# A change to a kernel

A Trainium2 kernel in Tile. Each change is traced through the code before it is run; then its result is given, and at the end why.

## The inputs

From the reference program:

~~~python
D_MODEL = 1024
BATCH = 1
SEQ = 512
DEPTH = 1
CTX_LEN = 256
GRID_W = 64
M_HEADS = 4
M_WIDTH = D_MODEL
M_HEAD_DIM = M_WIDTH // M_HEADS
CHUNK = 64
H_WIDTH = D_MODEL
HY_ORDER = 2
HY_EMB = 33
HY_BANDS = (HY_EMB - 1) // 2
HY_FILTER_WIDTH = 64
DECAY_TARGET = 1e-2
FAST_DECAY_PCT = 0.3
SLOW_DECAY_PCT = 1.5
SHORT_CONV = 3
D_FF = ((8 * D_MODEL + 3 * 256 - 1) // (3 * 256)) * 256
EPS = 1e-6
NEG = -1e30
K_OFF = 0
V_OFF = M_WIDTH
G_OFF = 2 * M_WIDTH
Q_OFF = G_OFF + 4 * M_HEADS
O_OFF = Q_OFF + M_WIDTH
HY_OFF = O_OFF + M_WIDTH
MG_OFF = HY_OFF + 3 * H_WIDTH
N_IN = MG_OFF + 2 * D_MODEL
R_O = O_OFF - Q_OFF
R_HY = HY_OFF - Q_OFF
R_GM = MG_OFF - Q_OFF
R_GH = R_GM + D_MODEL
kernel_name = "hybrid_mlstm_hyena_diffusion_block"
~~~

The reference program's inputs, by name, type and shape:

~~~text
x: float32 [1, 512, 1024]
c: float32 [1, 1024]
ctx: float32 [1, 256, 1024]
c_ctx: float32 [1024]
w_ada: float32 [1, 1024, 6144]
b_ada: float32 [1, 6144]
norm1_g: float32 [1, 1024]
w_in: float32 [1, 1024, 9232]
b_in: float32 [1, 9232]
kq_conv_w: float32 [1, 3, 2048]
kq_conv_b: float32 [1, 2048]
m_norm_g: float32 [1, 1024]
hy_conv_w: float32 [1, 3, 3072]
hy_conv_b: float32 [1, 3072]
hy_w1: float32 [1, 33, 64]
hy_b1: float32 [1, 64]
hy_w2: float32 [1, 64, 64]
hy_b2: float32 [1, 64]
hy_w3: float32 [1, 64, 64]
hy_b3: float32 [1, 64]
hy_w4: float32 [1, 64, 4096]
hy_freq: float32 [1, 64]
hy_decay: float32 [1, 2, 2, 1024]
hy_skip: float32 [1, 2, 1024]
w_pm: float32 [1, 1024, 1024]
w_ph: float32 [1, 1024, 1024]
w_out: float32 [1, 1024, 1024]
norm2_g: float32 [1, 1024]
ffn_w1: float32 [1, 1024, 2816]
ffn_w3: float32 [1, 1024, 2816]
ffn_w2: float32 [1, 2816, 1024]
final_g: float32 [1024]
~~~

## The kernel

This version passes the check below. Parts that the changes do not touch are left out, as marked.

~~~python
import math
from contextlib import contextmanager
import numpy as np
import concourse.bass as bass
import concourse.tile as tile
from concourse import mybir
F32 = mybir.dt.float32
F32R = mybir.dt.float32r
AF = mybir.ActivationFunctionType
ALU = mybir.AluOpType
PSUM = bass.MemoryType.PSUM
DRAM = bass.MemoryType.DRAM
D = 1024
SEQ = 512
CTX = 256
ROW = 64
NH = 4
DH = 256
DFF = 2816
KT = D // 128
FT = DFF // 128
EPS = 1e-6
NEG = -1e30
EMB = 33
SCRATCH = 8192
FW = 64
OFF_K, OFF_V, OFF_G, OFF_Q = 0, 1024, 2048, 2064
OFF_O = OFF_Q + D
OFF_H = OFF_O + D
OFF_GM = OFF_H + 3 * D
OFF_GH = OFF_GM + D
TWO_PI_HI = 6.28125
TWO_PI_LO = 2.0 * math.pi - 6.28125
MAGIC = 12582912.0
PI_IN = 3.1415925
VECS = [("cc", (KT, 2)), ("negt", (4,)), ("bin", (64,)), ("convw", (40, 3)), ("convb", (40,)), ("bada", (48, 2)),
# ... lines 37 to 72 left out
def lay_out(inp):
    a = {k: np.asarray(v) for k, v in inp.items()}
    c = shape_constants()
    def feat(x):
        t = x.shape[0]
        return x.T.reshape(KT, 128, t).transpose(1, 0, 2)
    def cols(v):
        return v.reshape(-1, 128).T
    def ftiles(w):
        k, f = w.shape
        return w.reshape(k // 128, 128, f // 128, 128).transpose(2, 1, 0, 3)
# ... lines 84 to 108 left out
    c["convb"] = cols(np.concatenate([kqb, hb]))
    def two(w):
        r, k = w.shape
        o = np.zeros((2, r, 2, k), np.float32)
        o[0, :, 0] = o[1, :, 1] = w
        return o.reshape(2 * r, 2 * k)
# ... lines 115 to 127 left out
    c["w1"] = ftiles(a["ffn_w1"][0])
    c["w3"] = ftiles(a["ffn_w3"][0])
    c["w2"] = ftiles(a["ffn_w2"][0])
    c["vecs"] = np.concatenate([c.pop(k).reshape(128, -1) for k, _ in VECS], 1)
    net = np.zeros((128, 256 + 128 + 128 + 256 + 4), np.float32)
    at = 0
# ... lines 134 to 140 left out
def build(nc, tc, I, out, dbg=None):
    from contextlib import ExitStack
    st = ExitStack()
    def pool(name, bufs=1, space=None, **kw):
        if space is not None:
            kw["space"] = space
        return tc.tile_pool(name=name, bufs=bufs, **kw)
    P0 = st.enter_context(pool("p0"))
    PW = st.enter_context(pool("pw"))
    psG = st.enter_context(pool("psg", 4, PSUM))
    psH = st.enter_context(pool("psh", 4, PSUM))
    PD = st.enter_context(pool("pd", 1, DRAM))
    act, dve, pe, gp = nc.scalar, nc.vector, nc.tensor, nc.gpsimd
    dma = nc.sync.dma_start
    store = nc.gpsimd.dma_start
    uid = [0]
    PR = [0]
    BUFS = {"hb": 6, "K": 2, "cx2": 2, "wr": 4, "dx": 6, "dy": 6, "st": 3, "s2": 6, "big": 16, "uh": 2, "ul": 2, "hTh": 8, "hTl": 8, "wa": 4}
    HOME = {}
    def T(p, shape, dt=F32, tag=None, bufs=None):
        uid[0] += 1
        p = HOME.get(tag, p)
        bufs = BUFS.get(tag, bufs)
        kw = {} if bufs is None else {"bufs": bufs}
        nm = f"{tag or 't'}_{uid[0]}"
        return p.tile(list(shape), dt, tag=tag or nm, name=nm, **kw)
    tails = []
    NQ, XA, AH, AQ, W0 = 4, (False, False), (2, 2), 2, (3, 0)
    def place(p, *tags):
        for tag, shape in tags:
            T(p, shape, F32, tag, 1)
    def bank(p=None):
        return T(p or psH, [128, 512], F32, "bank")
    def dump(name, ap):
        if dbg is not None and name in dbg:
            dma(dbg[name], ap)
    def load(p, key, shape, tag=None, src=None):
        t = T(p, shape, F32, tag or key)
        dma(t[:], I[key] if src is None else src)
        return t
    def split(hi, lo, x):
        act.activation(hi, x, AF.Copy)
        dve.tensor_sub(lo, x, hi.bitcast(F32))
    def store_halves(x, hi, dst):
        act.activation(hi.bitcast(F32R), x, AF.Copy)
        dve.tensor_sub(x.bitcast(F32R), x, hi)
        store(dst[0], hi)
        store(dst[1], x)
    def load_halves(hi, lo, src):
        gp.dma_start(hi, src[0].bitcast(F32R))
        gp.dma_start(lo, src[1].bitcast(F32R))
    def both(t, *at):
        return [t[(slice(None), i) + at] for i in range(2)]
    def mm3(o, wh, wl, xh, xl, first, last):
        pe.matmul(o, wh, xh, start=first, stop=False)
        pe.matmul(o, wh, xl, start=False, stop=False)
        return pe.matmul(o, wl, xh, start=False, stop=last)
    WMAX = 1088
    def wsplit(src, shape):
        n = int(np.prod(shape[1:]))
        raw = T(PW, [128, WMAX], F32, "wr")
        hi = T(PW, [128, WMAX], F32R, "wh", 4)
        lo = T(PW, [128, WMAX], F32R, "wl", 4)
        def view(t):
            v = t[:, :n]
            return v if len(shape) == 2 else v.rearrange("p (a b) -> p a b", a=shape[1])
        with tc.high_priority(PR[0]):
            if isinstance(src, list):
                for s, sl in src:
                    dma(view(raw)[:, :, sl], s)
            else:
                dma(view(raw), src)
            split(hi[:, :n], lo[:, :n], raw[:, :n])
        return view(hi), view(lo)
# ... lines 215 to 217 left out
    vec, at = {}, 0
# ... lines 219 to 224 left out
    n1g, n2g, fing, mng = (vec[k] for k in ("n1g", "n2g", "fing", "mng"))
# ... lines 226 to 233 left out
    modT = T(P0, [128, 6, KT, 2], F32, "modT")
    silc = None
    FT_K, FT_Q, FT_O, FT_H, FT_GM, FT_GH = 0, 8, 16, 24, 48, 56
    CV_K, CV_Q, CV_H = 0, 8, 16
# ... lines 238 to 253 left out
    raws = []
    def ada_slots(p, half):
        def rows(tag, n=2):
            return [T(p, [128, 512], F32, tag)[:] for _ in range(n)]
        slots = [rows("hTh"), rows("hTh"), rows("hTl"), rows("hTl")]
# ... lines 259 to 267 left out
        return slots
    def ada_load(p, half, slots):
        units = {}
        for kp in range(KT // 2):
            for a in range(2):
                if half == 0 and (kp, a) == W0:
                    dma(raws[0][:, :1024].rearrange("p (a b) -> p a b", a=KT), I["win"][FT_Q])
                u = slots.pop(0)
                for b in range(2):
                    dma(u[b], I["wada1"][half, kp, a, :, 2 * b : 2 * b + 2].rearrange("p a b -> p (a b)"))
                    for kk in range(2):
                        units[2 * kp + kk, 2 * a + b] = u[b][:, 256 * kk : 256 * kk + 256]
        return units
    def ada_first(p, half, units, tag):
        ps = bank()
        for k in range(KT):
# ... lines 284 to 304 left out
        def wada(j):
            w = T(PW, [128, WMAX], F32, "wr")[:, :D]
            dma(w, I["wada"][j])
            return w
# ... lines 309 to 320 left out
    def ada_row():
        th = T(PW, [128, WMAX], F32, "wr")[:, :D]
        dma(crow[:], I["crow"].broadcast_to([128, D]))
        act.activation(th, crow[:], AF.Tanh, scale=0.5)
        dve.tensor_scalar_mul(crow[:], crow[:], 0.5)
        dve.scalar_tensor_tensor(crow[:], th, 1.0, crow[:], op0=ALU.add, op1=ALU.mult)
    def rms_bcast(sums, nblk, pbank, p, tag):
        v = T(PW, [128, 8], F32, "rv", 2)
        for i, c in enumerate(sums if isinstance(sums, list) else [sums]):
            dve.tensor_scalar(v[:, i : i + c.shape[-1]], c, 1.0 / D, EPS, op0=ALU.mult, op1=ALU.add)
        r = T(PW, [128, 8], F32, "rr", 2)
        gp.tensor_tensor(r[:, :nblk], v[:, :nblk], negh[:, :nblk], op=ALU.pow)
        for b in range(nblk):
            pe.matmul(pbank[:, 128 * b : 128 * b + 128], r[:, b : b + 1].broadcast_to([128, 128]), ident, start=True, stop=True)
    def sq_sums(acc, x, k, nblk, p, tag, ps=None):
        n = 128 * nblk
        if k == 0:
            act.activation(acc[:, :n], x, AF.Square)
        else:
            sq = T(p, [128, 512], F32, tag)
            act.activation(sq[:, :n], x, AF.Square)
            dve.tensor_add(acc[:, :n], acc[:, :n], sq[:, :n])
        if k == KT - 1:
            for b in range(nblk):
                pe.matmul(ps[:, b : b + 1], acc[:, 128 * b : 128 * b + 128], ones[:, 0:1], start=True, stop=True)
    def filter_network(p, net):
        zT, w1, w2 = net[: 2 * EMB, :256], net[: 2 * EMB, 256:384], net[:, 384:512]
        w3, vec = net[:, 512:768].rearrange("p (a b) -> p a b", a=2), net[:, 768:772]
        F = T(p, [128, 4, SEQ], F32, "hb")
# ... lines 350 to 375 left out
    def spectrum_load(p, o, c):
        dec, skip = spectrum_vectors(p, o, c)
        act.activation(dec[:], dec[:], AF.Abs)
        return dec, skip, wsplit(I["hw4"][o, c].rearrange("p f n -> p (f n)"), [128, 512])
    def spectrum_vectors(p, o, c):
        dec = T(p, [128, 512], F32, "fd", 1)
        dma(dec[:], I["hdec"][o, c].rearrange("a f n -> a (f n)").broadcast_to([128, 512]))
        skip = T(p, [1, 256], F32, "fs", 1)
        dma(skip[:], I["hskip"][o, c])
        return dec, skip
    def filter_spectrum(p, pk, stack, negt, tabs, o, c, loaded):
# ... lines 387 to 402 left out
        sh = T(p, [128, 2, 4, 256], F32R, "hb")
        sl = T(p, [128, 2, 4, 256], F32R, "hb")
# ... lines 405 to 407 left out
        def acc(o_, terms):
            for i, (t, s, r) in enumerate(terms):
                mm3(o_, th[:, t], tl[:, t], sh[:, s, r], sl[:, s, r], i == 0, i == len(terms) - 1)
        def cosr(r):
            return 2 * r
        def nsin(r):
            return 2 * r + 1
# ... lines 415 to 425 left out
        flat = ee[:].rearrange("p e r n -> p e (r n)")
# ... lines 427 to 431 left out
        K = T(pk, [128, 2, 4, 256], F32, "K")
# ... lines 433 to 436 left out
    def long_conv(p, uh, ul, K, tabs, inv, mid, lag):
        th, tl = tabs
        ih, il = inv
        F = [None] * 4
        ee = T(p, [128, 4, 2, 256], F32, "hb")
        flat = ee[:].rearrange("p e r n -> p e (r n)")
        for a, b in ((0, 2), (1, 3)):
            F = []
# ... lines 445 to 453 left out
        X = T(p, [128, 2, 4, 256], F32, "hb")
# ... lines 455 to 466 left out
        Y = T(p, [128, 2, 4, 256], F32, "hb")
        dve.tensor_sub(Y[:, 0], t1[:, 0], t1[:, 1])
        dve.tensor_add(Y[:, 1], t2[:, 0], t2[:, 1])
        PM = T(p, [128, 2, 2, 2, 256], F32, "hb")
        dve.tensor_add(PM[:, 0], Y[:, :, 0:2], Y[:, :, 2:4])
        dve.tensor_sub(PM[:, 1], Y[:, :, 0:2], Y[:, :, 2:4])
        G = T(p, [128, 4, 2, 256], F32, "hb")
        P_, R_ = PM[:, 0, :, 0], PM[:, 0, :, 1]
        M_, S_ = PM[:, 1, :, 0], PM[:, 1, :, 1]
# ... lines 476 to 483 left out
        for r in range(4):
            split(Gh[:, r], Gl[:, r], G[:, r])
        mid()
        ys = []
        with behind(lag):
            for q in range(2):
                y = bank()
                for r in (2 * q, 2 * q + 1):
                    o_ = y[:, 256 * (r % 2) : 256 * (r % 2) + 256]
                    for i in range(2):
                        mm3(o_, ih[:, 2 * r + i], il[:, 2 * r + i], Gh[:, r, i], Gl[:, r, i], i == 0, i == 1)
                ys.append(y)
        return ys
    def gemm(ps, wh, wl, xh, xl, n, ks=range(KT)):
        for k in ks:
            m = mm3(ps[:, :n], wh[:, k], wl[:, k], xh[k][:, :n], xl[k][:, :n], k == 0, k == KT - 1)
        tails.append(m.ins)
    def behind(lag=0):
        return tc.issue_after(tails[-1 - lag])
    def conv3_late(p, b, n, row, cv, tag):
        cb = T(p, [128, 512], F32, tag)
        act.activation(cb[:, :n], b, AF.Identity, bias=convb[:, cv : cv + 1], scale=convw[:, cv, 1:2])
        taps3(cb, b, n, row, cv)
        return cb
    def taps3(cb, pb, n, row, cv):
        c3 = cb[:, :n].rearrange("p (r t) -> p r t", t=row)
        p3 = pb[:, :n].rearrange("p (r t) -> p r t", t=row)
        w0, w2 = convw[:, cv, 0:1], convw[:, cv, 2:3]
        dve.scalar_tensor_tensor(c3[:, :, 1:], p3[:, :, :-1], w0, c3[:, :, 1:], op0=ALU.mult, op1=ALU.add)
        dve.scalar_tensor_tensor(c3[:, :, :-1], p3[:, :, 1:], w2, c3[:, :, :-1], op0=ALU.mult, op1=ALU.add)
    def conv3(p, ps, n, row, ft, cv, tag, keep=None):
        with tc.high_priority(PR[0]):
            pb = T(p, [128, 512], F32, tag)
            cb = T(p, [128, 512], F32, keep or tag)
            act.activation(cb[:, :n], ps[:, :n], AF.Identity, bias=convm["b"][:, cv : cv + 1], scale=convw[:, cv, 1:2])
            act.activation(pb[:, :n], ps[:, :n], AF.Identity, bias=bin_[:, ft : ft + 1])
            taps3(cb, pb, n, row, cv)
        return cb
    def hy_tile(p, hT, which, i, tag, keep=None):
        ft = FT_H + 8 * which + i
        wh, wl = wsplit(I["win"][ft], [128, KT, 128])
        ps = bank(psG)
        gemm(ps, wh, wl, hT[0], hT[1], SEQ)
        return conv3(p, ps, SEQ, ROW, ft, CV_H + 8 * which + i, tag, keep)
    def to_tokens(cv):
        ps = bank()
        v = cv[:].rearrange("p (m r) -> p r m", r=4)
        for r in range(4):
            pe.transpose(ps[:, 128 * r : 128 * r + 128], v[:, r], ident)
        return ps[:].rearrange("p (r n) -> p r n", r=4)
    Kd = T(PD, [128, 2, 4, 2, 4, 256], F32, "Kd")
    hhd = T(PD, [128, 2, KT, SEQ], F32, "hhd")
    gmd = T(PD, [128, 2, KT, SEQ], F32, "gmd")
    kd = T(PD, [128, KT, SEQ + CTX], F32, "kd")
    qd = T(PD, [128, KT, SEQ], F32, "qd")
    od = T(PD, [128, KT, SEQ], F32, "od")
    vd = T(PD, [128, NH, 6, 256], F32, "vd")
    hmd = T(PD, [128, 2, KT, SEQ], F32, "hmd")
    y2d = T(PD, [128, KT, SEQ], F32, "y2d")
    gates = T(P0, [128, 6, 16], F32, "gates")
    bgb = T(P0, [128, 16], F32, "bgb")
    dma(bgb[:], I["bg"].broadcast_to([128, 16]))
    NV = 258
    def v_weights(h):
        w = 272 if h == 0 else 256
        parts = []
        for kh in range(2):
            src = [(I["wv"][h, kh], slice(0, 256))]
            if h == 0:
                src.append((I["wg"][kh], slice(256, 272)))
            parts.append(wsplit(src, [128, 4, w]))
        return parts
    def v_head(p, h, parts):
        w = 272 if h == 0 else 256
        bvb = T(p, [128, 256], F32, "s2")
        dma(bvb[:], I["bv"][:, 256 * h : 256 * h + 256].broadcast_to([128, 256]))
        per = 1 if h == 0 else 2
        for b0 in range(0, 6, per):
            ps = bank(psG)
            for j in range(per):
                b = b0 + j
                src, tb = (hT, b) if b < 4 else (hcT, b - 4)
                tk = slice(128 * tb, 128 * tb + 128)
                o = ps[:, 256 * j : 256 * j + w]
                for k in range(KT):
                    wh, wl = (z[:, k % 4] for z in parts[k // 4])
                    xh, xl = src[0][k][:, tk], src[1][k][:, tk]
                    pe.matmul(o, xh, wh, start=bool(k == 0), stop=False)
                    pe.matmul(o, xh, wl, start=False, stop=False)
                    m = pe.matmul(o, xl, wh, start=False, stop=bool(k == KT - 1))
            tails.append(m.ins)
            with tc.high_priority(PR[0]):
                vf = T(p, [128, 2, 256], F32, "s2")
                dve.tensor_tensor(
                    vf[:, :per], ps[:, : 256 * per].rearrange("p (a b) -> p a b", a=per),
                    bvb[:].rearrange("p (a b) -> p a b", a=1).broadcast_to([128, per, 256]), op=ALU.add,
                )
                store(vd[:, h, b0 : b0 + per], vf[:, :per])
            if h == 0:
                dve.tensor_add(gates[:, b0], ps[:, 256:272], bgb[:])
    def silu2(p, c, n, dst):
        with tc.high_priority(PR[0]):
            th = T(p, [128, 512], F32, "s2")
            act.activation(th[:, :n], c[:, :n], AF.Tanh, scale=0.5)
            dve.scalar_tensor_tensor(th[:, :n], th[:, :n], 1.0, c[:, :n], op0=ALU.add, op1=ALU.mult)
            store(dst, th[:, :n])
    def k_tile(p, ft):
        wh, wl = wsplit(I["win"][ft], [128, KT, 128])
        ps, pc = bank(psG), bank(psG)
        gemm(ps, wh, wl, hT[0], hT[1], SEQ)
        gemm(pc, wh, wl, hcT[0], hcT[1], CTX)
        c = conv3(p, ps, SEQ, ROW, ft, CV_K + ft, "s2")
        silu2(p, c, SEQ, kd[:, ft, :SEQ])
        c = conv3(p, pc, CTX, CTX, ft, CV_K + ft, "s2")
        silu2(p, c, CTX, kd[:, ft, SEQ:])
    def q_tile(p, i):
        wh, wl = wsplit(I["win"][FT_Q + i], [128, KT, 128])
        ps = bank(psG)
        gemm(ps, wh, wl, hT[0], hT[1], SEQ)
        c = conv3(p, ps, SEQ, ROW, FT_Q + i, CV_Q + i, "s2")
        silu2(p, c, SEQ, qd[:, i])
    def q_late(p, i):
        c = conv3_late(p, qb[i], SEQ, ROW, CV_Q + i, "s2")
        silu2(p, c, SEQ, qd[:, i])
    def gate_tile(p, ft, dst, tag="s2"):
        wh, wl = wsplit(I["win"][ft], [128, KT, 128])
        ps = bank(psG)
        gemm(ps, wh, wl, hT[0], hT[1], SEQ)
        with tc.high_priority(PR[0]):
            g = T(p, [128, SEQ], F32, tag)
            act.activation(g[:], ps[:], AF.Tanh, bias=bhalf[:, ft : ft + 1], scale=0.5)
            store(dst, g[:])
    G = {}
    def gate_math(p):
        pack = T(p, [128, 2048], F32, "hb")
        used = [0]
        def S(n, tag, dt=F32):
            if dt != F32 or tag in ("ad", "ao", "ax", "em"):
                return T(P0, [128] + n, dt, tag)
            m = int(np.prod(n))
            v = pack[:, used[0] : used[0] + m]
            used[0] += m
            if len(n) > 1:
                nm = "abcd"[: len(n)]
                v = v.rearrange(f"p ({' '.join(nm)}) -> p {' '.join(nm)}", **{q: w for q, w in zip(nm, n)})
            return v
# ... lines 630 to 650 left out
        ps = bank()
        L = ps[:, 0:48].rearrange("p (b d h) -> p b d h", b=6, d=2)
# ... lines 653 to 659 left out
        LF, B = lb[:, 0], lb[:, 1]
# ... lines 661 to 696 left out
        pf = bank()
# ... lines 698 to 706 left out
        R = S([14, 2, 4], "rt")
# ... lines 708 to 740 left out
    def target_rows():
        rr = T(PM_, [128, 512], F32R, "rrow")
        gp.memset(rr[:].bitcast(F32), 0.0)
        for q, (g0, n) in enumerate(((0, 4), (4, 4), (8, 3), (11, 3))):
            pr = bank()
            for j in range(n):
                pe.transpose(pr[:16, 128 * j : 128 * j + 128], G["rhl"][:, g0 + j].bitcast(F32), ident)
            act.activation(rr[32 * q : 32 * q + 16, : 128 * n], pr[:16, : 128 * n], AF.Copy)
        G["rr"] = rr
    PIECE = (
# ... lines 751 to 753 left out
    def parts(dt=F32):
        return T(PM_, [128, 10, 128], dt, "dy"), T(PM_, [128, 8, 128], dt, "dx")
    def piece(w, d, s):
        t0, n, i, off = PIECE[d][s]
        return w[i][:, off : off + n]
    def decay(h, d):
        w = parts()
        rr = G["rr"]
        def rows(q, n, masked=False):
            ps = bank()
            s_ = sel[:, 8 * q + 4 * d + h : 8 * q + 4 * d + h + 1].broadcast_to([128, 128])
            pe.matmul(ps[:, :n], s_, rr[:, :n], start=True, stop=not masked)
            if masked:
                pe.matmul(ps[:, :n], identr[:], mask[:, d : d + 1].broadcast_to([128, 4, 128]), start=False, stop=True)
            return ps
        def put(s, b0, n, ps, c0, bias):
            act.activation(
                piece(w, d, s)[:, b0 : b0 + n], ps[:, c0 : c0 + 128 * n].rearrange("p (a b) -> p a b", a=n), AF.Exp, bias=bias
            )
# ... lines 773 to 781 left out
        for s, ps, c0 in ((o[0], p1, 0), (o[1], p2, 0), (o[2], p2, 256)):
            put(s, 1 if d == 0 else 0, PIECE[d][s][1] - 1, ps, c0, G["ao"][:, d, s, h : h + 1])
        return w
    def staged(src, n, hi, lo, a=None):
        t = T(PW, [128, WMAX], F32, "wr")[:, :n]
        if a:
            t = t.rearrange("p (a b) -> p a b", a=a)
        dma(t, src)
        split(hi, lo, t)
    def load_head(h):
        kh, kl = (T(PT, [128, 2048], F32R, "K")[:, :1536].rearrange("p (a b) -> p a b", a=2) for _ in range(2))
        qh, ql = T(PT, [128, 2, SEQ], F32R, "uh"), T(PT, [128, 2, SEQ], F32R, "ul")
        staged(qd[:, 2 * h : 2 * h + 2], 2 * SEQ, qh[:], ql[:], 2)
        if h == 0:
            fill(next(cf))
        for i in range(2):
            staged(kd[:, 2 * h + i], SEQ + CTX, kh[:, i], kl[:, i])
        return (qh, ql), (kh, kl)
    weighed, valued = [], []
    def load_values(h):
        Vh, Vl = T(PM_, [128, 6, NV], F32R, "vh"), T(PM_, [128, 6, NV], F32R, "vl")
        gp.memset(Vh[:, :, 256:257].bitcast(F32), 1.0)
        gp.memset(Vh[:, :, 257:258].bitcast(F32), 0.0)
        gp.memset(Vl[:, :, 256:258].bitcast(F32), 0.0)
        n0 = len(nc.cur_bb.bb.instructions)
        for b, n in ((0, 4), (4, 2)):
            staged(vd[:, h, b : b + n], 256 * n, Vh[:, b : b + n, :256], Vl[:, b : b + n, :256], n)
        valued[:] = last_of(nc.cur_bb.bb.instructions[n0:])
        return Vh, Vl
    def last_of(traced):
        ends = {i.engine: i for i in traced if i.engine in (nc.vector.engine, nc.scalar.engine)}
        return list(ends.values())
    @contextmanager
    def issued_behind(ends):
        with ExitStack() as stack:
            for i in ends:
                stack.enter_context(tc.issue_after(i))
            yield
# ... lines 820 to 832 left out
    def halves(Dm):
        wh, wl = parts(F32R), parts(F32R)
        for i in (1, 0):
            split(wh[i][:], wl[i][:], Dm[i][:])
        return wh, wl
    def values(h, d, W, V, den, hs):
        (wh, wl), (Vh, Vl) = W, V
# ... lines 840 to 855 left out
    def head_norm(hs):
        for t in range(4):
            stt = T(PM_, [128, 6], F32, "bst", 2)
            mv = T(PM_, [128, 2], F32, "mv", 2)
            rs = T(PM_, [128, 1], F32, "rs", 2)
            dve.bn_stats(out=stt[:], in_=hs[:, t])
            dve.bn_aggr(out=mv[:], in_=stt[:])
            dve.tensor_scalar_add(rs[:], mv[:, 1:2], EPS)
            gp.tensor_tensor(rs[:], rs[:], negh[:, :1], op=ALU.pow)
            dve.tensor_scalar(hs[:, t], hs[:, t], mv[:, 0:1], rs[:], op0=ALU.subtract, op1=ALU.mult)
    def head_gate(h):
        o = [T(PM_, [128, SEQ], F32, "s2") for _ in range(2)]
        for i in range(2):
            dma(o[i][:], od[:, 2 * h + i])
        return o
    def head_out(h, hs, o, keep=False):
        kept = []
        pt = [bank(), bank()]
        for t in range(4):
            for i in range(2):
                pe.transpose(pt[i][:, 128 * t : 128 * t + 128], hs[:, t, 128 * i : 128 * i + 128], ident)
        for i in range(2):
            hg = T(PM_, [128, 512], F32, "s2")
            act.activation(hg[:], pt[i][:], AF.Copy, scale=mngh[:, 2 * h + i : 2 * h + i + 1])
            dve.scalar_tensor_tensor(hg[:], o[i][:], 1.0, hg[:], op0=ALU.add, op1=ALU.mult)
            if keep:
                kept.append(hg)
            else:
                store_halves(hg[:], o[i][:], both(hmd, 2 * h + i))
        return kept
    P1 = ExitStack()
    PT = st.enter_context(pool("pt"))
    HOME.update({t: PT for t in ("hTh", "hTl", "K", "uh", "ul", "s2")})
    amod = T(P0, [128, KT, 2], F32, "amod")
    PH = P1.enter_context(pool("ph"))
# ... lines 891 to 896 left out
    fl = T(PH, [128, 10, 128], F32R, "dfl", 1)
    def tables(key, hi, lo, n):
        for j in range(0, n, 8):
            m = min(8, n - j)
            raw = T(PW, [128, WMAX], F32, "wr")
            v = raw[:, : 128 * m].rearrange("p (a b) -> p a b", a=m)
            dma(v, I[key][:, j : j + m])
            split(hi[:, j : j + m], lo[:, j : j + m], v)
    def spectrum(o, c, loaded=None):
        return filter_spectrum(PH, PH, stack, negt, (fh, fl), o, c, loaded or spectrum_load(PH, o, c))
    xt, cxt = [], []
# ... lines 908 to 922 left out
    slots = [ada_slots(PH, i) for i in range(2)]
    units = [ada_load(PH, 0, slots[0])]
    ada = ada_first(PH, 0, units[0], "s2")
    def ahead(n):
        for _ in range(n):
            m = next(ada)
        return m
# ... lines 930 to 939 left out
    early = []
    def early_split(i):
        raw, *hl = [
            v[:, :1024].rearrange("p (a b) -> p a b", a=KT) for v in (raws[i], T(PW, [128, WMAX], F32R, "wh", 4), T(PW, [128, WMAX], F32R, "wl", 4))
        ]
        first = act.activation(hl[0], raw, AF.Copy).ins
        early.append(hl)
        yield first
        dve.tensor_sub(hl[1], raw, hl[0].bitcast(F32))
# ... lines 949 to 963 left out
    hT = ([], [])
    def modulate(x, hi, lo, k, i, on_act):
        a_, b_ = amod[:, k, i : i + 1], modT[:, 0, k, i : i + 1]
        high = act.activation(hi, x, AF.Identity, bias=b_, scale=a_).ins
        t = x if on_act else T(PH, [128, 512], F32, "s2")[:, : x.shape[-1]]
        if on_act:
            act.activation(t, x, AF.Identity, bias=b_, scale=a_)
        else:
            dve.tensor_scalar(t, x, a_, b_, op0=ALU.mult, op1=ALU.add)
        return high, dve.tensor_sub(lo, t, hi.bitcast(F32)).ins
    def modulated(p):
        for k in range(4 * p, 4 * p + 4):
            for i, t in enumerate(("hTh", "hTl")):
                hT[i].append(T(PT, [128, SEQ], F32R, t))
            low = modulate(xt[k], hT[0][k][:], hT[1][k][:], k, 0, XA[p])
        return low
    def part(i, p):
        gemm(qps[i], *early[i], *hT, SEQ, range(4 * p, 4 * p + 4))
        if p:
            act.activation(qb[i], qps[i][:], AF.Identity, bias=bin_[:, FT_Q + i : FT_Q + i + 1])
# ... lines 984 to 1029 left out
    def fetch(o, c):
        K = T(PH, [128, 2, 4, 256], F32, "K")
        dma(K[:], Kd[:, o, c])
        return K
    later = ada_later(0, 3 * KT)
    def background():
        next(later, None)
    open_spectrum = []
    def next_spectrum(between=None):
        if open_spectrum:
            with behind():
                list(open_spectrum.pop())
        if between:
            between(PH)
        if sp:
            open_spectrum.append(spectrum(*sp.pop(0)))
            next(open_spectrum[0])
            next(open_spectrum[0])
# ... lines 1048 to 1061 left out
    CF = (1, 1, 0, 1, 1, 1, 1)
# ... lines 1063 to 1065 left out
        fills.append(lambda i=i: gate_tile(PH, FT_O + i, od[:, i]))
# ... lines 1067 to 1069 left out
    def fill(n):
        for _ in range(n):
            if fills:
                fills.pop(0)()
# ... lines 1074 to 1076 left out
        def finish(which, i, cv):
            sl = slice(128 * i, 128 * i + 128)
            with behind():
                tk = to_tokens(cv)
            if which == 0:
                split(u[0][:, :, sl], u[1][:, :, sl], tk)
            else:
                act.activation(g1[:, :, sl], tk, AF.Copy)
# ... lines 1085 to 1087 left out
                cv = hy_tile(PH, hT, which, 2 * c + i, "s2")
# ... lines 1089 to 1098 left out
        def mid0():
            fill(BF[c][0])
            x2.extend(hy_tile(PH, hT, 2, 2 * c + i, "s2", "cx2") for i in range(2))
        def mid1():
            ahead.append(signal(c + 1) if c < 3 else None)
            fill(BF[c][1])
# ... lines 1105 to 1131 left out
    PMS = ExitStack()
    PM_ = PMS.enter_context(pool("pm", reuse_waits="tile"))
    place(PM_, ("rrow", [128, 512]), ("mask", [128, 256]), ("identr", [128, 128]), ("sel", [128, 32]), ("selr", [128, 32]),
          ("dy", [128, 1280]), ("dx", [128, 1024]))
    def reload(src, hi, lo, ks=range(KT)):
        xs = ([], [])
        for k in ks:
            xs[0].append(hi())
            xs[1].append(lo())
            load_halves(xs[0][-1][:], xs[1][-1][:], both(src, k))
        return xs
    def scr():
        return T(PT, [128, SEQ], F32, "s2")
    def slots(tag, dt=F32R):
        return lambda: T(PT, [128, SEQ], dt, tag)
    def ph_tiles():
        hh = reload(hhd, slots("hTh"), slots("hTl"))
        for d in range(KT):
            wh, wl = wsplit(I["wph"][d], [128, KT, 128])
            g = scr()
            dma(g[:], gmd[:, 1, d])
            ps = bank(psG)
            gemm(ps, wh, wl, hh[0], hh[1], SEQ)
            dve.scalar_tensor_tensor(g[:], g[:], 1.0, ps[:], op0=ALU.add, op1=ALU.mult)
            store(y2d[:, d], g[:])
            yield
    fill(next(cf))
    L = load_head(0)
    fill(next(cf))
    V = load_values(0)
    sel = T(PM_, [128, 32], F32R, "sel")
    selr = load(PM_, "sel", [128, 32], "selr")
    act.activation(sel[:], selr[:], AF.Copy)
    mask = T(PM_, [128, 2, 128], F32R, "mask")
    maskr = load(PM_, "mask", [128, 2, 128], "s2")
    act.activation(mask[:], maskr[:], AF.Copy)
    identr = T(PM_, [128, 128], F32R, "identr")
    act.activation(identr[:], ident, AF.Copy)
    target_rows()
    def steps(n):
        for _ in range(n):
            background()
    Dm = [decay(0, d) for d in range(2)]
    fill(next(cf))
    weigh(0, L[0], L[1], Dm)
    fill(next(cf))
    W = [halves(Dm[d]) for d in range(2)]
    fill(next(cf))
    ada_row()
    steps(2)
    ph = ph_tiles()
    ST = (0, 0, 0, 0)
    PHN = ((0, 1), (1, 1), (1, 1), (0, 0))
    done = []
    def beside(h, i):
        for _ in range(PHN[h][i]):
            with issued_behind(valued if i == 0 else ()):
                next(ph)
        steps(ST[h])
    def late(keep=False):
        if done:
            with behind():
                ends.extend(head_out(*done.pop(), keep))
    ends = []
    for h in range(NH):
# ... lines 1197 to 1199 left out
        if last:
            sp_ = [T(PT, [128, 2048], F32R, "K") for _ in range(2)]
            parts_ = [[v[:, 512 * j : 512 * j + 512] for j in range(4)] for v in sp_]
            for i, tag in enumerate(("uh", "ul")):
                v = T(PT, [128, 2, SEQ], F32R, tag)
                parts_[i] += [v[:, 0], v[:, 1]]
            its = [iter(v) for v in parts_]
            hm = reload(hmd, lambda: next(its[0]), lambda: next(its[1]), range(4))
        else:
            with issued_behind(weighed):
                L = load_head(h + 1)
# ... lines 1211 to 1217 left out
                fill(len(fills))
            beside(h, 0)
            late()
            weigh(h + 1, L[0], L[1], Dm)
        values(h, 1, W[1], V, den, hs)
        if last:
            late(True)
        else:
            V = load_values(h + 1)
            W = [halves(Dm[d]) for d in range(2)]
            beside(h, 1)
        with tc.high_priority(PR[0] if last else 0):
            head_norm(hs)
        done.append((h, hs, head_gate(h)))
    for t in ends:
        for i in range(2):
            hm[i].append(next(its[i]))
        split(hm[0][-1], hm[1][-1], t[:])
    next(ph)
    next(ph)
    with behind():
        ends = head_out(*done.pop(), True)
    PMS.close()
    PF = st.enter_context(pool("pf", reuse_waits="tile"))
    BUFS["big"] = 36
    g1h = T(P0, [128, KT], F32, "g1h")
    g2h = T(P0, [128, KT], F32, "g2h")
    am2 = T(P0, [128, KT], F32, "am2")
    def big(dt=F32R):
        return T(PF, [128, SEQ], dt, "big")
    def half(t, hf):
        return t[:, 256 * hf : 256 * hf + 256]
    for t in ends:
        hi, lo = big(), big()
        split(hi[:], lo[:], t[:])
        hm[0].append(hi)
        hm[1].append(lo)
    for _ in ph:
        pass
    def staged_gemms(key, xs, n, last, finish, total, each=1):
        opened = []
        for d in range(total):
            wh, wl = wsplit(I[key][d], [128, KT, 128])
            ps = bank(psG)
            if d < n:
                gemm(ps, wh, wl, *xs, SEQ, range(last))
                opened.append((ps, wh, wl))
                if d < n - 1:
                    continue
                for j, (ps, wh, wl) in enumerate(opened):
                    with behind():
                        gemm(ps, wh, wl, *xs, SEQ, range(last, KT))
                    finish(j, ps)
            else:
                gemm(ps, wh, wl, *xs, SEQ)
                finish(d, ps)
    y = ([], [])
    def merge(d, ps):
        g = scr()
        dma(g[:], gmd[:, 0, d])
        t = scr()
        dma(t[:], y2d[:, d])
        dve.scalar_tensor_tensor(g[:], g[:], 1.0, ps[:], op0=ALU.add, op1=ALU.mult)
        dve.tensor_add(g[:], g[:], t[:])
        y[0].append(big())
        y[1].append(big())
        split(y[0][-1][:], y[1][-1][:], g[:])
        steps(2)
    staged_gemms("wpm", hm, 3, 6, merge, KT)
    dve.tensor_scalar_mul(g1h[:], modT[:, 2, :, 0], 0.5)
    def out_tile(ps, n, d, g, c0, x, xo, acc):
        sl = slice(c0, c0 + n)
        dve.scalar_tensor_tensor(xo[:, sl], ps[:, :n], g[:, d : d + 1], x[:, sl], op0=ALU.mult, op1=ALU.add)
        sq = acc if d == 0 else scr()
        act.activation(sq[:, sl], xo[:, sl], AF.Square)
        if 0 < d < KT - 1:
            dve.tensor_add(acc[:, sl], acc[:, sl], sq[:, sl])
        return sq
    def half_sums(acc, sq, hf):
        cols = []
        for b in range(2):
            sl = slice(256 * hf + 128 * b, 256 * hf + 128 * b + 128)
            s_ = bank()[:, 0:1]
            pe.matmul(s_, acc[:, sl], ones[:, 0:1], start=True, stop=False)
            pe.matmul(s_, sq[:, sl], ones[:, 0:1], start=False, stop=True)
            cols.append(s_)
        return cols
    def half_rms(cols):
        rb = bank()
        rms_bcast(cols, 2, rb, PF, "s2")
        return rb
    xq = [T(PT, [128, 4, SEQ], F32, "K") for _ in range(2)]
    x1, xr = [v[:, i] for v in xq for i in range(4)], []
    acc1 = scr()
    LAST = 4
    for d in range(KT):
        xr.append(scr() if d < KT - LAST else big(F32))
        dma(xr[-1][:], I["xT"][:, d])
    def project(d, ps):
        out_tile(ps, SEQ, d, g1h, 0, xr[d], x1[d], acc1)
        steps(2)
    staged_gemms("wout", y, 2, KT - 1, project, KT - LAST)
    dve.scalar_tensor_tensor(am2[:], modT[:, 4, :, 0], 1.0, n2g, op0=ALU.add, op1=ALU.mult)
    ws = [wsplit(I["wout"][d], [128, KT, 128]) for d in range(KT - LAST, KT)]
    h2 = ([slots("hTh")() for _ in range(KT)], [slots("hTl")() for _ in range(KT)])
    def last_tile(hf, d):
        wh, wl = ws[d - KT + LAST]
        ps = bank(psG)
        gemm(ps, wh, wl, [half(t, hf) for t in y[0]], [half(t, hf) for t in y[1]], 256)
        return out_tile(ps, 256, d, g1h, 256 * hf, xr[d], x1[d], acc1)
    def norm2(hf, cols):
        with behind():
            rb = half_rms(cols)
        ts = []
        for k in range(KT):
            if k % 2 == 0:
                pair = scr()
            ts.append(half(pair, k % 2))
            m = dve.scalar_tensor_tensor(ts[k], half(x1[k], hf), am2[:, k : k + 1], rb[:, :256], op0=ALU.mult, op1=ALU.mult)
            act.activation(half(h2[0][k], hf), ts[k], AF.Identity, bias=modT[:, 3, k, 0:1])
        with tc.issue_after(m.ins):
            for k in range(KT):
                hi = half(h2[0][k], hf).bitcast(F32)
                dve.scalar_tensor_tensor(half(h2[1][k], hf), ts[k], modT[:, 3, k, 0:1], hi, op0=ALU.add, op1=ALU.subtract)
    for d in range(KT - LAST, KT):
        sq = last_tile(0, d)
    sq1 = last_tile(1, KT - LAST)
    with behind():
        cols = half_sums(acc1, sq, 0)
    sq1 = last_tile(1, KT - LAST + 1)
    norm2(0, cols)
    for d in range(KT - LAST + 2, KT):
        sq1 = last_tile(1, d)
    def high_first(ps, wh, wl, hf):
        n = 0
        for w, x in ((wh, 0), (wl, 0), (wh, 1)):
            for k in range(KT):
                n += 1
                m = pe.matmul(ps, w[:, k], half(h2[x][k], hf), start=n == 1, stop=n == 3 * KT)
        tails.append(m.ins)
    ff = ([], [])
    lead = {}
    jobs = [("w1", 0), ("w3", 0), ("w1", 1), ("w3", 1)]
    wlead = [wsplit(I[n][f], [128, KT, 128]) for n, f in jobs]
    for hf in range(2):
        for (n, f), (wh, wl) in zip(jobs, wlead):
            if hf == 0:
                if len(lead) == 1:
                    with behind():
                        cols = half_sums(acc1, sq1, 1)
                if len(lead) == 2:
                    norm2(1, cols)
                lead[n, f] = bank(psG)
            high_first(half(lead[n, f], hf), wh, wl, hf)
    later = ada_later(3 * KT, 4 * KT)
    def up(n, f):
        if (n, f) in lead:
            return lead[n, f]
        wh, wl = wsplit(I[n][f], [128, KT, 128])
        ps = bank(psG)
        gemm(ps, wh, wl, h2[0], h2[1], SEQ)
        return ps
    for f in range(FT):
        pa = up("w1", f)
        pb = up("w3", f)
        t = scr()
        act.activation(t[:], pa[:], AF.Tanh, scale=0.5)
        dve.scalar_tensor_tensor(t[:], t[:], 1.0, pa[:], op0=ALU.add, op1=ALU.mult)
        dve.tensor_tensor(t[:], t[:], pb[:], op=ALU.mult)
        if f < 4:
            pair = T(PT, [128, 2, SEQ], F32R, ("uh", "ul")[f % 2])
            hl = pair[:, 0], pair[:, 1]
        else:
            hl = big(), big()
        for i in range(2):
            ff[i].append(hl[i])
        split(hl[0][:], hl[1][:], t[:])
        background()
    dve.tensor_scalar_mul(g2h[:], modT[:, 5, :, 0], 0.5)
    acc2 = scr()
    def last_norm(hf, sq):
        rb = half_rms(half_sums(acc2, sq, hf))
        r2 = rb[:, :256].rearrange("p (a n) -> p a n", a=1).broadcast_to([128, 2, 256])
        for d in range(0, KT, 2):
            t = scr()[:].rearrange("p (a n) -> p a n", a=2)
            dve.tensor_tensor(t, xq[d // 4][:, d % 4 : d % 4 + 2, 256 * hf : 256 * hf + 256], r2, op=ALU.mult)
            dma(half2(out, d, hf), t)
    def half2(o, d, hf):
        return o[:, d : d + 2, 256 * hf : 256 * hf + 256]
    for d in range(KT):
        ws = []
        for k0 in (0, 8, 16):
            n = min(8, FT - k0)
            wh, wl = wsplit(I["w2"][d, :, k0 : k0 + n], [128, n, 128])
            ws += [(wh[:, k], wl[:, k]) for k in range(n)]
        for c0, n in ((0, SEQ),) if d < KT - 1 else ((0, 256), (256, 256)):
            ps = bank(psG)
            sl = slice(c0, c0 + n)
            for k in range(FT):
                mm3(ps[:, :n], ws[k][0], ws[k][1], ff[0][k][:, sl], ff[1][k][:, sl], k == 0, k == FT - 1)
            sq = out_tile(ps, n, d, g2h, c0, x1[d], x1[d], acc2)
            act.activation(x1[d][:, sl], x1[d][:, sl], AF.Copy, scale=fing[:, d : d + 1])
            if n < SEQ:
                last_norm(c0 // 256, sq)
    st.close()
def kernel(**inputs):
    import concourse.bacc as bacc
    from concourse.bass_utils import run_bass_kernel_spmd
    nc = bacc.Bacc("TRN2", target_bir_lowering=False, num_devices=1, dynamic_dma_scratch_size=SCRATCH)
    arrays = lay_out(inputs)
    aps = {k: nc.dram_tensor(f"in_{k}", v.shape, F32, kind="ExternalInput").ap() for k, v in arrays.items()}
    o = nc.dram_tensor("out_y", (128, KT, SEQ), F32, kind="ExternalOutput").ap()
    with tile.TileContext(nc) as tc:
        build(nc, tc, aps, o)
    r = run_bass_kernel_spmd(nc, [{f"in_{k}": v for k, v in arrays.items()}], core_ids=[0])
    y = r.results[0]["out_y"]
    return np.ascontiguousarray(y.transpose(2, 1, 0).reshape(1, SEQ, D))
~~~

## The check

Each version is built for the chip and then run in the instruction-level simulator with its race detector on. The run must end, and the outputs must be finite and agree with the reference within bounds. A version can fail by a data race, a semaphore race, a deadlock, NaN or inf, wrong values, a read of memory that it has not written, or a refusal by the build. The simulator fills memory that was never written with NaN and refuses most reads of bytes that still belong to an earlier tile. Tile gives a tile its slot at its first write; tiles of one tag take their slots in the order in which the code first writes them, while other ready work may be reordered; a deadlock over slots is found when the kernel is built.

## Change 1, to the kernel above

~~~diff
--- before.py
+++ after.py
@@ -540,6 +540,7 @@
     vd = T(PD, [128, NH, 6, 256], F32, "vd")
     hmd = T(PD, [128, 2, KT, SEQ], F32, "hmd")
     y2d = T(PD, [128, KT, SEQ], F32, "y2d")
+    x1d = T(PD, [128, KT, SEQ], F32, "x1d")
     gates = T(P0, [128, 6, 16], F32, "gates")
     bgb = T(P0, [128, 16], F32, "bgb")
     dma(bgb[:], I["bg"].broadcast_to([128, 16]))
@@ -1239,7 +1240,7 @@
         ends = head_out(*done.pop(), True)
     PMS.close()
     PF = st.enter_context(pool("pf", reuse_waits="tile"))
-    BUFS["big"] = 36
+    BUFS["big"] = 34
     g1h = T(P0, [128, KT], F32, "g1h")
     g2h = T(P0, [128, KT], F32, "g2h")
     am2 = T(P0, [128, KT], F32, "am2")
@@ -1315,6 +1316,7 @@
         dma(xr[-1][:], I["xT"][:, d])
     def project(d, ps):
         out_tile(ps, SEQ, d, g1h, 0, xr[d], x1[d], acc1)
+        store(x1d[:, d], x1[d])
         steps(2)
     staged_gemms("wout", y, 2, KT - 1, project, KT - LAST)
     dve.scalar_tensor_tensor(am2[:], modT[:, 4, :, 0], 1.0, n2g, op0=ALU.add, op1=ALU.mult)
@@ -1325,14 +1327,12 @@
         ps = bank(psG)
         gemm(ps, wh, wl, [half(t, hf) for t in y[0]], [half(t, hf) for t in y[1]], 256)
         return out_tile(ps, 256, d, g1h, 256 * hf, xr[d], x1[d], acc1)
+    scaled = [big(F32) for _ in range(KT)]
     def norm2(hf, cols):
         with behind():
             rb = half_rms(cols)
-        ts = []
+        ts = [half(t, hf) for t in scaled]
         for k in range(KT):
-            if k % 2 == 0:
-                pair = scr()
-            ts.append(half(pair, k % 2))
             m = dve.scalar_tensor_tensor(ts[k], half(x1[k], hf), am2[:, k : k + 1], rb[:, :256], op0=ALU.mult, op1=ALU.mult)
             act.activation(half(h2[0][k], hf), ts[k], AF.Identity, bias=modT[:, 3, k, 0:1])
         with tc.issue_after(m.ins):
@@ -1348,6 +1348,7 @@
     norm2(0, cols)
     for d in range(KT - LAST + 2, KT):
         sq1 = last_tile(1, d)
+    store(x1d[:, KT - LAST :], xq[1][:])
     def high_first(ps, wh, wl, hf):
         n = 0
         for w, x in ((wh, 0), (wl, 0), (wh, 1)):
@@ -1355,7 +1356,7 @@
                 n += 1
                 m = pe.matmul(ps, w[:, k], half(h2[x][k], hf), start=n == 1, stop=n == 3 * KT)
         tails.append(m.ins)
-    ff = ([], [])
+    ff, raw = ([None] * FT, [None] * FT), []
     lead = {}
     jobs = [("w1", 0), ("w3", 0), ("w1", 1), ("w3", 1)]
     wlead = [wsplit(I[n][f], [128, KT, 128]) for n, f in jobs]
@@ -1377,22 +1378,106 @@
         ps = bank(psG)
         gemm(ps, wh, wl, h2[0], h2[1], SEQ)
         return ps
-    for f in range(FT):
+    def silu_half(a):
+        t = scr()
+        act.activation(t[:], a, AF.Tanh, scale=0.5)
+        dve.scalar_tensor_tensor(t[:], t[:], 1.0, a, op0=ALU.add, op1=ALU.mult)
+        return t
+    def gated(t, b):
+        raw.append(big())
+        dve.tensor_tensor(raw[-1][:].bitcast(F32), t[:], b, op=ALU.mult)
+    def ff_split(k, hi):
+        act.activation(hi, raw[k][:].bitcast(F32), AF.Copy)
+        dve.tensor_sub(raw[k][:], raw[k][:].bitcast(F32), hi.bitcast(F32))
+        ff[0][k], ff[1][k] = hi, raw[k]
+    KH, ring = KT // 2, [0]
+    def input_sums():
+        sh = modT[:, 3, :, 0]
+        dsh = T(PF, [128, KH], F32, "dsh", 1)
+        dve.tensor_sub(dsh[:], sh[:, KH:], sh[:, :KH])
+        for k in range(KH):
+            (l0, l1), (h0, h1) = ([half(scaled[j], i) for i in range(2)] for j in (k, k + KH))
+            dve.tensor_sub(l0, l1, l0)
+            dve.scalar_tensor_tensor(l1, h1, dsh[:, k : k + 1], l1, op0=ALU.add, op1=ALU.subtract)
+            dve.scalar_tensor_tensor(h1, h1, sh[:, k + KH : k + KH + 1], l0, op0=ALU.add, op1=ALU.subtract)
+            dve.scalar_tensor_tensor(h0, h0, sh[:, k + KH : k + KH + 1], h1, op0=ALU.add, op1=ALU.subtract)
+        pairs = [[T(PT, [128, 2, SEQ], F32R, t) for _ in range(2)] for t in ("uh", "ul")]
+        hl = [[t[:, j] for t in p for j in range(2)] for p in pairs]
+        for k in range(KT):
+            if k == KH:
+                for x in hl:
+                    x[:0] = [big()[:] for _ in range(KH)]
+            k_ = (k + KH) % KT
+            hi, lo = (x[k % KH] for x in hl)
+            split(hi, lo, scaled[k_][:])
+        return [[[x[k + k0][:, 256 * c : 256 * c + 256] for k in range(KH)] for x in hl] for k0, c in ((0, 0), (KH, 1), (0, 1), (KH, 0))]
+    def weight_sums(n, f):
+        H = KH * 128
+        r1, r2 = (T(PW, [128, WMAX], F32, "wr") for _ in range(2))
+        dma(r1[:, : 2 * H], I[n][f].rearrange("p a b -> p (a b)"))
+        dma(r2[:, : 2 * H], I[n][f + 1].rearrange("p a b -> p (a b)"))
+        a11, a12, a21, a22 = r1[:, :H], r1[:, H : 2 * H], r2[:, :H], r2[:, H : 2 * H]
+        def pair():
+            ring[0] += 1
+            if ring[0] % 5 == 0:
+                return T(PF, [128, 2 * H], F32R, "xh", 1), T(PF, [128, 2 * H], F32R, "xl", 1)
+            return T(PW, [128, WMAX], F32R, "wh", 4), T(PW, [128, WMAX], F32R, "wl", 4)
+        p, q, u, v = pair(), pair(), pair(), pair()
+        split(p[0][:, : 2 * H], p[1][:, : 2 * H], r1[:, : 2 * H])
+        split(q[0][:, :H], q[1][:, :H], a22)
+        gp.tensor_tensor(a11, a11, a21, op=ALU.subtract)
+        gp.tensor_tensor(a21, a21, a22, op=ALU.add)
+        gp.tensor_tensor(a22, a22, a11, op=ALU.subtract)
+        gp.tensor_tensor(a12, a12, a22, op=ALU.subtract)
+        split(u[0][:, : 2 * H], u[1][:, : 2 * H], r1[:, : 2 * H])
+        split(v[0][:, : 2 * H], v[1][:, : 2 * H], r2[:, : 2 * H])
+        def blocks(w, i):
+            return [[t[:, H * i + 128 * k : H * i + 128 * k + 128] for k in range(KH)] for t in w]
+        return dict(a11=blocks(p, 0), a12=blocks(p, 1), a22=blocks(q, 0), s3=blocks(u, 0), s4=blocks(u, 1), s1=blocks(v, 0), s2=blocks(v, 1))
+    def pair_up(n, f, ts, p):
+        w = weight_sums(n, f)
+        b11, b21, b22 = ([[half(t, hf) for t in x[k0 : k0 + KH]] for x in h2] for k0, hf in ((0, 0), (KH, 0), (KH, 1)))
+        b = [bank(p) for _ in range(4)]
+        for a, x, o in (("a11", b11, half(b[0], 0)), ("a12", b21, half(b[1], 0)), ("a22", ts[3], half(b[2], 0)), ("s3", ts[2], half(b[3], 0)),
+                        ("s4", b22, half(b[3], 1)), ("s1", ts[0], half(b[2], 1)), ("s2", ts[1], half(b[1], 1))):
+            for k in range(KH):
+                m = mm3(o, w[a][0][k], w[a][1][k], x[0][k], x[1][k], k == 0, k == KH - 1)
+        tails.append(m.ins)
+        c = T(PT, [128, 2048], F32, "K")[:, :1792].rearrange("p (a n) -> p a n", a=7)
+        def two(t):
+            return t[:].rearrange("p (a n) -> p a n", a=2)
+        def twice(i):
+            return c[:, i : i + 1].broadcast_to([128, 2, 256])
+        act.activation(c[:, 6], half(b[0], 0), AF.Copy)
+        dve.tensor_tensor(c[:, 0:5:4], two(b[1]), twice(6), op=ALU.add)
+        dve.tensor_tensor(c[:, 5:7], two(b[3]), twice(4), op=ALU.add)
+        dve.tensor_tensor(c[:, 2:4], two(b[2]), twice(5), op=ALU.add)
+        dve.tensor_tensor(c[:, 1], half(b[2], 1), c[:, 6], op=ALU.add)
+        flat = c.rearrange("p a n -> p (a n)")
+        return flat[:, :512], flat[:, 512:1024]
+    LEAD, EARLY = 4, 4
+    for f in range(LEAD):
         pa = up("w1", f)
         pb = up("w3", f)
-        t = scr()
-        act.activation(t[:], pa[:], AF.Tanh, scale=0.5)
-        dve.scalar_tensor_tensor(t[:], t[:], 1.0, pa[:], op0=ALU.add, op1=ALU.mult)
-        dve.tensor_tensor(t[:], t[:], pb[:], op=ALU.mult)
-        if f < 4:
-            pair = T(PT, [128, 2, SEQ], F32R, ("uh", "ul")[f % 2])
-            hl = pair[:, 0], pair[:, 1]
-        else:
-            hl = big(), big()
+        gated(silu_half(pa[:]), pb[:])
+        if f == 1:
+            ts = input_sums()
+    background()
+    early = 0
+    for f in range(LEAD, FT, 2):
+        t = [silu_half(a) for a in pair_up("w1", f, ts, psH)]
+        b = pair_up("w3", f, ts, psG)
         for i in range(2):
-            ff[i].append(hl[i])
-        split(hl[0][:], hl[1][:], t[:])
+            gated(t[i], b[i])
+        if early < EARLY and f > LEAD:
+            for _ in range(2):
+                ff_split(early, big()[:])
+                early += 1
         background()
+    free = [big()[:] for _ in range(FT - 8 - EARLY)]
+    free += [t[:, j] for t in [T(PT, [128, 2, SEQ], F32R, g) for g in ("uh", "ul", "uh", "ul")] for j in range(2)]
+    x1.clear()
+    xq = [T(PT, [128, 4, SEQ], F32, "K") for _ in range(2)]
     dve.tensor_scalar_mul(g2h[:], modT[:, 5, :, 0], 0.5)
     acc2 = scr()
     def last_norm(hf, sq):
@@ -1404,19 +1489,39 @@
             dma(half2(out, d, hf), t)
     def half2(o, d, hf):
         return o[:, d : d + 2, 256 * hf : 256 * hf + 256]
-    for d in range(KT):
-        ws = []
-        for k0 in (0, 8, 16):
-            n = min(8, FT - k0)
-            wh, wl = wsplit(I["w2"][d, :, k0 : k0 + n], [128, n, 128])
-            ws += [(wh[:, k], wl[:, k]) for k in range(n)]
+    def w2_part(d, k0):
+        n = min(8, FT - k0)
+        wh, wl = wsplit(I["w2"][d, :, k0 : k0 + n], [128, n, 128])
+        return [(wh[:, k], wl[:, k]) for k in range(n)]
+    def reload_x1(i):
+        store(xq[i][:], x1d[:, 4 * i : 4 * i + 4])
+        x1.extend(xq[i][:, j] for j in range(4))
+    pair = [bank() for _ in range(2)]
+    for k0 in (0, 8, 16):
+        ws = [w2_part(d, k0) for d in range(2)]
+        for k in range(k0, min(k0 + 8, FT)):
+            if ff[0][k] is None:
+                ff_split(k, free.pop(0))
+            for d in range(2):
+                m = mm3(pair[d][:], *ws[d][k - k0], ff[0][k][:], ff[1][k][:], k == 0, k == FT - 1)
+        if k0 < 16:
+            reload_x1(k0 // 8)
+    tails.append(m.ins)
+    def down_tile(d, ps, c0, n):
+        sl = slice(c0, c0 + n)
+        sq = out_tile(ps, n, d, g2h, c0, x1[d], x1[d], acc2)
+        act.activation(x1[d][:, sl], x1[d][:, sl], AF.Copy, scale=fing[:, d : d + 1])
+        return sq
+    for d in range(2):
+        down_tile(d, pair[d], 0, SEQ)
+    for d in range(2, KT):
+        ws = [w for k0 in (0, 8, 16) for w in w2_part(d, k0)]
         for c0, n in ((0, SEQ),) if d < KT - 1 else ((0, 256), (256, 256)):
             ps = bank(psG)
             sl = slice(c0, c0 + n)
             for k in range(FT):
                 mm3(ps[:, :n], ws[k][0], ws[k][1], ff[0][k][:, sl], ff[1][k][:, sl], k == 0, k == FT - 1)
-            sq = out_tile(ps, n, d, g2h, c0, x1[d], x1[d], acc2)
-            act.activation(x1[d][:, sl], x1[d][:, sl], AF.Copy, scale=fing[:, d : d + 1])
+            sq = down_tile(d, ps, c0, n)
             if n < SEQ:
                 last_norm(c0 // 256, sq)
     st.close()
~~~

### Trace

1. Hunks in order.
 - `x1d`: a new DRAM tile [128, 8, 512] in PD.
 - `BUFS["big"]`: 36 becomes 34, for [128, 512] tiles of 2 KiB per partition in PF.
 - `project`: stores x1 tiles 0-3 to `x1d`.
 - `scaled`: eight `big(F32)` tiles replace the `scr()` pairs in `norm2`.
 - `store(x1d[:, KT - LAST :], xq[1][:])`: stores x1 tiles 4-7.
 - `ff` becomes a list of 22 Nones per half, beside a list `raw`.
 - The f loop: four leading f tiles, then 9 pairs through `pair_up`. It brings `input_sums`, `weight_sums`, PF tags `dsh`, `xh`, `xl`, gp arithmetic, four banks per pair, and `c` in tag "K".
 - `free`: ten `big` tiles and eight views of uh/ul. `x1` is cleared and `xq` re-made in "K".
 - The w2 loop: d=0,1 run together in two psH banks while `ff_split` fills the remaining halves and `reload_x1` loads. Then d=2..7 run as before.

2. Is the seven-product algebra right? In `weight_sums`, a11 becomes A11-A21 (S3), a21 becomes A21+A22 (S1), a22 becomes A22-S3 (S2), a12 becomes A12-S2 (S4). So r1 holds [S3, S4] and r2 holds [S1, S2], as `blocks(u, ...)` and `blocks(v, ...)` name them.

3. Inputs. `scaled` holds the activation without its shift. l0 becomes l1-l0 = B12-B11 (T1). l1 becomes h1+dsh-l1 = B22-B12 (T3), since dsh is the shift difference. h1 becomes B22-T1 (T2). h0 becomes B21-T2 (T4 with the sign turned). Tiles 0-3 thus hold (T1, T3), tiles 4-7 hold (T4, T2). The split loop first sends tiles 4..7 into uh/ul; at k=4 it prepends four `big` tiles per list, so list index j corresponds to tile j. The returned picks (0,0), (4,1), (0,1), (4,0) are T1, T2, T3, T4, matching `ts[0]`..`ts[3]`.

4. Recombination. b[1] is [P2, P6], b[3] is [P7, P3], b[2] is [P4, P5], and c6 = P1. c0 = P2+P1 = C11, and c4 = P6+P1. c5 = P7+c4, c6 = P3+c4. c2 = P4+c5 = C21, c3 = P5+c5 = C22, c1 = P5+c6 = C12. `flat[:, :512]` is row f and `flat[:, 512:1024]` is row f+1. Each dve operation has one PSUM input, which the Trainium skill's PSUM page requires. The values are right.

5. PSUM flags. Does the second group of a bank damage the first? For b[3], s3 finishes its four k steps before s4 issues `start=True`. The PSUM page says the flag clears bits and not data, and the first group has no further matmul. That closes it. In the w2 head, `pair[0]` and `pair[1]` are separate banks, each with a single start at k=0 and stop at k=21.

6. GpSimd operands: r1 and r2 are SBUF tiles, so the ban on PSUM for GpSimd is not met. `gated` reads PSUM `pb` or SBUF `b[i]` on dve, and t is SBUF.

7. `x1d` order: stores at d=0..3 and one for tiles 4-7, both before `reload_x1`. Tile tracks the DRAM tile, so the loads follow the stores. The new `xq` takes "K" slots after the old ones' last readers: `norm2` and these stores. The `c` tiles use the same two slots between, in order, and each old `xq` is freed once its last reader is traced. Nothing reads x1 between.

8. Weight slots. `pair()` sends every fifth request to xh/xl (one slot each), the others to the four wh/wl slots. Call 1 uses four wh; call 2 uses xh first, then three wh. Matmuls consume p, q, u, v in the order they were written, so each wait falls on an earlier call's matmuls. Closed.

9. Slots of "big", by count. hm's late tiles: 4, freed after the wpm gemms. y: 16, and xr: 4, both live until the wout tiles end. scaled: 8. Peak so far with y, xr and scaled is 28 of 34. Then raw 0..3, and eight for `input_sums`, with y and xr freed when the wout tiles and `out_tile` finish. Scaled is freed after the splits. The ts eight last until the final `pair_up`. At the end of the pair loop, at most: raw 22, early 4, ts 8: that is 34, which just fits.

10. After the pair loop, does the count still fit? `ff_split` works in place for the low half: `ff[0][k], ff[1][k] = hi, raw[k]`. So all 22 raw tiles stay as low halves. The early calls run at f=6 and f=8, two each: 4 `big` high halves. `free = [big()[:] for _ in range(FT - 8 - EARLY)]` has 22-8-4 = 10 more. The remaining eight high halves come from four uh/ul tiles of two views each. The sum is 22+4+10 = 36 `big` tiles; the old code likewise had 18 x 2 = 36, with 36 slots.

11. Are all 36 live together? The d=2..7 loop reads `ff[0][k][:, sl]` and `ff[1][k][:, sl]` for every k in 0..21, the last at d=7. So none of the 26 tiles held before `free` can be released in the w2 head. Slots are taken at first write: k=4..11 take the eight slots that ts gives back, reaching 34. At k=12 `act.activation(hi, raw[k]...)` needs a 35th. The earliest release of any of the 34 is after d=7's matmuls. Those matmuls also read ff[0][12], which is what the activation would write. The cycle is closed on any order: the write waits for a release that waits for a reader of that write. Popping uh/ul first would not alter it, as all 36 are needed.

12. Could `free` alias fewer tiles? Each `big()` call makes a new tile through `p.tile`, and `bufs=34` comes from `BUFS.get(tag)`. No later line raises it.

13. Space: growth is 8 KiB for xh/xl less 4 KiB for two `big` slots; P0's tiles are partly left out, so the total cannot be formed.

14. Weighing. The arithmetic, PSUM groups, DRAM round trip and weight slots all close. The one fault found is 36 simultaneously live tiles on 34 slots of tag "big", certain on every schedule and met when slots are allotted at the build. The forecast is a deadlock over slots.

Verdict before the run: it deadlocks (chance of passing: 4 in 100).

### Result

The version deadlocked.

~~~text
DeadlockException: Deadlock detected!
Tile big_1854_11085 (needed by I-11210, InstActivation from kernel.py::1390) is waiting for a slot of tag 'big' of pool 'pf' (bufs=34); all of that tag's slots are held by big_1492_8639, big_1494_8644, big_1517_8757, big_1527_8824, big_1561_9070, big_1562_9072, big_1596_9319, big_1597_9321, big_1598_9323, big_1599_9326, big_1633_9574, big_1634_9576, big_1635_9578, big_1636_9581, big_1670_9829, big_1671_9831, big_1705_10078, big_1706_10080, big_1740_10327, big_1741_10329, big_1775_10576, big_1776_10578, big_1810_10825, big_1811_10827, big_1844_11073, big_1845_11075, big_1846_11077, big_1847_110 [cut]
Tile wh_1885_11312 (needed by I-11315, InstActivation from kernel.py::182) is waiting for a slot of tag 'wh' of pool 'pw' (bufs=4); all of that tag's slots are held by wh_1872_11167, wh_1875_11173, wh_1878_11244, wh_1881_11250.
Tile wr_1898_11407 (needed by I-11410, InstDMACopy from kernel.py::212) is waiting for a slot of tag 'wr' of pool 'pw' (bufs=4); all of that tag's slots are held by wr_1884_11311, wr_1887_11317, wr_1890_11323, wr_1895_11401.
If the tiles on a line above must be live at the same time, raise bufs= for their tag or give some of them another tag.
  line 1535, in kernel: with tile.TileContext(nc) as tc:
~~~

## Trying a fix

Steps 10, 11 and 14 found this. `big_1854_11085` is the ninth tile of `free`, k=12's high half, and 'big' has bufs=34; the held list is cut. The wh and wr waits follow from it. Two high halves need another home: the finished `h2` frees "hTh".

~~~diff
--- before.py
+++ after.py
@@ -1475,5 +1475,6 @@
                 early += 1
         background()
-    free = [big()[:] for _ in range(FT - 8 - EARLY)]
+    free = [big()[:] for _ in range(FT - 10 - EARLY)]
+    free += [slots("hTh")()[:] for _ in range(2)]
     free += [t[:, j] for t in [T(PT, [128, 2, SEQ], F32R, g) for g in ("uh", "ul", "uh", "ul")] for j in range(2)]
     x1.clear()
~~~

The `big` count becomes 22 raw, 4 early and 8 from `free`: 34 on 34 slots, the last eight in the slots of `ts`. The two "hTh" tiles have the same shape and dtype and wait only for the last `pair_up` to read `h2`, so no space is added. The remaining risks are a numerical bound or race that the deadlock hid. Chance of passing: 85 in 100.

The patched version was refused by the build.

~~~text
DOES NOT COMPILE: [INTERNAL_ERROR] [NCC_INLA001] Unhandled exception with message: === BIR verification failed ===
Reason: Instruction output is consumed by FP32r matmult I-11110 but is not rounded to FP32r
Instruction: I-8640
Opcode: TensorTensor
Instruction Source: (TensorTensor: I-8640)Source Kernel "kernel:"File "kernel.py",line 1388
Output index: 0
Argument AP:
Access Pattern: [[512,128],[1,512]]
Offset: 0
Memory Location: {big_1492_8639}@SB<0,169824>(128x2048)#Internal DebugInfo: <big_1492_8639||[128, 512]>
[cut]
~~~

### A second try, on top of the first

The slot deadlock is gone; the build now refuses what it hid. I-8640, line 1388, is the `dve.tensor_tensor` in `gated`, and its location big_1492_8639 is `raw[0]`. It writes that F32R tile as F32, unrounded. `ff_split` later overwrites the same tile with a rounded low half, and FP32r matmul I-11110, likely in the w2 loop, reads it. The refusal shows that the check does not let the later `tensor_sub` stand for the first write. All 22 `raw` tiles share this. The product must stay unrounded or its low half is lost, so here it goes into an F32 tile, and each low half into an F32R place of its own. Eighteen splits then need 36 homes: 16 in "hTh" and "hTl", 8 views of "uh" and "ul", and 12 of "big".

~~~diff
--- before.py
+++ after.py
@@ -1385,10 +1385,9 @@
         return t
     def gated(t, b):
-        raw.append(big())
-        dve.tensor_tensor(raw[-1][:].bitcast(F32), t[:], b, op=ALU.mult)
-    def ff_split(k, hi):
-        act.activation(hi, raw[k][:].bitcast(F32), AF.Copy)
-        dve.tensor_sub(raw[k][:], raw[k][:].bitcast(F32), hi.bitcast(F32))
-        ff[0][k], ff[1][k] = hi, raw[k]
+        raw.append(big(F32))
+        dve.tensor_tensor(raw[-1][:], t[:], b, op=ALU.mult)
+    def ff_split(k, hi, lo):
+        split(hi, lo, raw[k][:])
+        ff[0][k], ff[1][k] = hi, lo
     KH, ring = KT // 2, [0]
     def input_sums():
@@ -1472,10 +1471,10 @@
         if early < EARLY and f > LEAD:
             for _ in range(2):
-                ff_split(early, big()[:])
+                ff_split(early, big()[:], big()[:])
                 early += 1
         background()
-    free = [big()[:] for _ in range(FT - 10 - EARLY)]
-    free += [slots("hTh")()[:] for _ in range(2)]
+    free = [slots(g)()[:] for g in ("hTh", "hTl") for _ in range(KT)]
     free += [t[:, j] for t in [T(PT, [128, 2, SEQ], F32R, g) for g in ("uh", "ul", "uh", "ul")] for j in range(2)]
+    free += [big()[:] for _ in range(2 * (FT - EARLY) - len(free))]
     x1.clear()
     xq = [T(PT, [128, 4, SEQ], F32, "K") for _ in range(2)]
@@ -1503,5 +1502,5 @@
         for k in range(k0, min(k0 + 8, FT)):
             if ff[0][k] is None:
-                ff_split(k, free.pop(0))
+                ff_split(k, free.pop(0), free.pop(0))
             for d in range(2):
                 m = mm3(pair[d][:], *ws[d][k - k0], ff[0][k][:], ff[1][k][:], k == 0, k == FT - 1)
~~~

No FP32r matmul reads a `raw` tile any more. At the end of the pair loop "big" holds at most 8 early halves, 18 raw tiles and 8 of `ts`: 34 of 34. Each later split releases its raw tile, and the last 12 `big` tiles find at most 14 others live. The "hTh" and "hTl" slots wait only for readers of `h2`. No slot is added. What remains is a further refusal, or a race or wrong value that no run has yet reached. Chance of passing: 82 in 100.

The patched version passed the check.

The run confirms the slot count and the F32R typing together; the version was not run on a chip. The patch cures both faults and keeps the seven products and the d=0,1 head. It gives up the in-place low half, so each early split takes two `big` tiles. That I-11110 lies in the w2 loop stays an inference.

## Why change 1 failed

The rule, from the code and the messages: tiles of one tag that must live together cannot exceed its bufs. Before the change, 18 pairs of halves met 36 slots, and each product lay in a `scr()` tile that was free after its `split`.

The build stopped at that count, and a second fault stood behind it. A computed result written into a tile whose memory an FP32r matmul reads must be rounded. The refused build shows that a later rounded overwrite of the same tile does not excuse an earlier unrounded product written through `.bitcast(F32)`. The bitcast alone is not the fault: the memsets of `rr` and `Vh` use it too, and the kernel with them passes. The old loop kept this rule too: the unrounded product was in an F32 tile, and only the F32R results of `split` went to the matmuls.

Both rules point to one repair. A `raw` tile of its own dtype ends its life at its split, and the finished `h2` slots carry 16 of the 36 halves that are split after the pair loop.

On a chip. The build stops while the instructions are being ordered, so no program exists and nothing reaches a chip.

The trace in hindsight. Steps 10 and 11 decided it. The trace did not reach the second fault: step 10 noted the in-place low half for its count alone, and step 14 names slots as "the one fault found", while the rounding of `raw` was refused once the slots fitted. Two side remarks are false. Step 1 counts "four banks per pair"; `[bank(p) for _ in range(4)]` is per `pair_up` call, and each pair of f tiles makes two calls, so eight banks. Step 7 says an old `xq` is freed "once its last reader is traced"; its release depends on all its accessors having run. Recounted and sound: at most 34 at the end of the pair loop (step 9), the old 18 x 2 = 36 (step 10), and the seven products (steps 2 to 4). The stopped builds could not test the values; the patched version, which keeps the seven-product and weight-slot lines, passed. Step 13 rested on left-out lines, omitted the small `dsh` tile from the growth and gave no total.

To carry over. When an edit makes a tag's tiles live longer, adds live tiles to it or lowers its bufs, count every tile of that tag that is live until the last reader, and find the first write that exceeds the count. Then check that each computed result written into a tile that an FP32r matmul reads is rounded, even one that a later write replaces.
